# Score-tile placement in PSUM and order of masking and row maxima inside the shared attention helper `attend`

A Trainium2 kernel in Tile, reviewed for correctness before it was run.

## The reference

~~~python
import math
import jax, jax.numpy as jnp
from jax import lax
import numpy as np
D_MODEL = 1024
BATCH = 1
SEQ = 512
DEPTH = 2
MEM_LEN = 256
ROPE_THETA = 10000.0
EPS = 1e-6
Q_BLOCK = 128
MAX_POS_OFFSET = 4096
DIFF_HEADS = 8
DIFF_HEAD_DIM = 64
DIFF_V_DIM = 2 * DIFF_HEAD_DIM
DIFF_QK_W = DIFF_HEADS * 2 * DIFF_HEAD_DIM
DIFF_V_W = DIFF_HEADS * DIFF_V_DIM
MLA_HEADS = 8
MLA_Q_LORA = 384
MLA_KV_LORA = 256
MLA_NOPE_DIM = 64
MLA_ROPE_DIM = 32
MLA_V_DIM = 64
MLA_QK_DIM = MLA_NOPE_DIM + MLA_ROPE_DIM
MLA_V_W = MLA_HEADS * MLA_V_DIM
CROSS_HEADS = 4
CROSS_HEAD_DIM = 128
CROSS_W = CROSS_HEADS * CROSS_HEAD_DIM
N_BRANCHES = 3
D_FF = 4 * D_MODEL
IN_SIZES = (DIFF_QK_W, DIFF_QK_W, DIFF_V_W, MLA_Q_LORA, MLA_KV_LORA + MLA_ROPE_DIM, CROSS_W, N_BRANCHES * D_MODEL)
IN_WIDTH = sum(IN_SIZES)
kernel_name = "hybrid_diffattn_mla_memxattn_sqrelu"
def rmsnorm(x, gain):
    xf = x.astype(jnp.float32)
    y = xf * lax.rsqrt(jnp.mean(xf * xf, axis=-1, keepdims=True) + EPS)
    return (y * gain.astype(jnp.float32)).astype(x.dtype)
def rotary_tables(positions, dim):
    inv_freq = ROPE_THETA ** (-jnp.arange(0, dim, 2, dtype=jnp.float32) / dim)
    ang = positions.astype(jnp.float32)[..., None] * inv_freq
    return jnp.cos(ang), jnp.sin(ang)
def rotary(x, cos, sin):
    xf = x.astype(jnp.float32)
    x1, x2 = jnp.split(xf, 2, axis=-1)
    return jnp.concatenate([x1 * cos - x2 * sin, x2 * cos + x1 * sin], axis=-1).astype(x.dtype)
def causal_block_attention(q, k, v, scale):
    B, S, H, M, Dk = q.shape
    nb = S // Q_BLOCK
    qb = q.reshape(B, nb, Q_BLOCK, H, M, Dk).transpose(1, 0, 2, 3, 4, 5)
    key_pos = jnp.arange(S)
    def one_block(args):
        q_blk, blk = args
        s = jnp.einsum('bqhmd,bkhmd->bhmqk', q_blk, k).astype(jnp.float32) * scale
        q_pos = blk * Q_BLOCK + jnp.arange(Q_BLOCK)
        mask = key_pos[None, :] <= q_pos[:, None]
        s = jnp.where(mask, s, -jnp.inf)
        p = jax.nn.softmax(s, axis=-1).astype(v.dtype)
        return jnp.einsum('bhmqk,bkhd->bqhmd', p, v)
    out = lax.map(one_block, (qb, jnp.arange(nb)))
    return out.transpose(1, 0, 2, 3, 4, 5).reshape(B, S, H, M, v.shape[-1])
def diff_attention(q, k, v, q_gain, k_gain, lam_vecs, out_gain, cos, sin, layer_idx):
    B, S, _ = q.shape
    q = q.reshape(B, S, DIFF_HEADS, 2, DIFF_HEAD_DIM)
    k = k.reshape(B, S, DIFF_HEADS, 2, DIFF_HEAD_DIM)
    v = v.reshape(B, S, DIFF_HEADS, DIFF_V_DIM)
    c, s_ = cos[:, :, None, None, :], sin[:, :, None, None, :]
    q = rotary(rmsnorm(q, q_gain), c, s_)
    k = rotary(rmsnorm(k, k_gain), c, s_)
    o = causal_block_attention(q, k, v, DIFF_HEAD_DIM ** -0.5)
    lam_init = 0.8 - 0.6 * math.exp(-0.3 * layer_idx)
    lv = lam_vecs.astype(jnp.float32)
    lam = jnp.exp(jnp.sum(lv[0] * lv[1])) - jnp.exp(jnp.sum(lv[2] * lv[3])) + lam_init
    o = o[:, :, :, 0, :] - lam.astype(o.dtype) * o[:, :, :, 1, :]
    o = rmsnorm(o, out_gain) * (1.0 - lam_init)
    return o.reshape(B, S, DIFF_V_W)
def latent_attention(c_q, c_kv_kr, qa_gain, w_qb, kva_gain, w_kvb, q_gain, k_gain, cos, sin):
    B, S, _ = c_q.shape
    q = (rmsnorm(c_q, qa_gain) @ w_qb).reshape(B, S, MLA_HEADS, MLA_QK_DIM)
    q_nope, q_rope = jnp.split(q, [MLA_NOPE_DIM], axis=-1)
    q_rope = rotary(q_rope, cos[:, :, None, :], sin[:, :, None, :])
    c_kv, k_rope = jnp.split(c_kv_kr, [MLA_KV_LORA], axis=-1)
    kv = (rmsnorm(c_kv, kva_gain) @ w_kvb).reshape(B, S, MLA_HEADS, MLA_NOPE_DIM + MLA_V_DIM)
    k_nope, v = jnp.split(kv, [MLA_NOPE_DIM], axis=-1)
    k_rope = rotary(k_rope, cos, sin)
    k_rope = jnp.broadcast_to(k_rope[:, :, None, :], (B, S, MLA_HEADS, MLA_ROPE_DIM))
    q = rmsnorm(jnp.concatenate([q_nope, q_rope], axis=-1), q_gain)
    k = rmsnorm(jnp.concatenate([k_nope, k_rope], axis=-1), k_gain)
    o = causal_block_attention(q[:, :, :, None, :], k[:, :, :, None, :], v, MLA_QK_DIM ** -0.5)
    return o.reshape(B, S, MLA_V_W)
def memory_cross_attention(q, mem_n, w_mem_kv, q_gain, k_gain):
    B, S, _ = q.shape
    q = rmsnorm(q.reshape(B, S, CROSS_HEADS, CROSS_HEAD_DIM), q_gain)
    kv = (mem_n @ w_mem_kv).reshape(B, mem_n.shape[1], 2, CROSS_HEADS, CROSS_HEAD_DIM)
    k = rmsnorm(kv[:, :, 0], k_gain)
    v = kv[:, :, 1]
    s = jnp.einsum('bshd,bmhd->bhsm', q, k).astype(jnp.float32) * (CROSS_HEAD_DIM ** -0.5)
    p = jax.nn.softmax(s, axis=-1).astype(v.dtype)
    o = jnp.einsum('bhsm,bmhd->bshd', p, v)
    return o.reshape(B, S, CROSS_W)
def setup_inputs(seed: int = 0) -> dict:
    key = jax.random.key(seed)
    ks = iter(jax.random.split(key, 40))
    L = DEPTH
    def nrm(shape, fan_in, scale=1.0):
        return jax.random.normal(next(ks), shape, jnp.float32) * (scale * fan_in ** -0.5)
    def gain(shape):
        return 1.0 + 0.02 * jax.random.normal(next(ks), shape, jnp.float32)
    res_scale = (2 * DEPTH) ** -0.5
    x = jax.random.normal(next(ks), (BATCH, SEQ, D_MODEL), jnp.float32)
    mem = jax.random.normal(next(ks), (BATCH, MEM_LEN, D_MODEL), jnp.float32)
    offset = jax.random.randint(next(ks), (BATCH, 1), 0, MAX_POS_OFFSET, dtype=jnp.int32)
    positions = (offset + jnp.arange(SEQ, dtype=jnp.int32)[None, :]).astype(jnp.int32)
    return {
        "x": x,
        "mem": mem,
        "positions": positions,
        "g_mix": gain((L, D_MODEL)),
        "w_in": nrm((L, D_MODEL, IN_WIDTH), D_MODEL),
        "b_gate": 0.01 * jax.random.normal(next(ks), (L, N_BRANCHES * D_MODEL), jnp.float32),
        "diff_q_gain": gain((L, DIFF_HEAD_DIM)),
        "diff_k_gain": gain((L, DIFF_HEAD_DIM)),
        "diff_lambda": 0.1 * jax.random.normal(next(ks), (L, 4, DIFF_HEAD_DIM), jnp.float32),
        "diff_out_gain": gain((L, DIFF_V_DIM)),
        "w_diff_o": nrm((L, DIFF_V_W, D_MODEL), DIFF_V_W),
        "mla_qa_gain": gain((L, MLA_Q_LORA)),
        "w_mla_qb": nrm((L, MLA_Q_LORA, MLA_HEADS * MLA_QK_DIM), MLA_Q_LORA),
        "mla_kva_gain": gain((L, MLA_KV_LORA)),
        "w_mla_kvb": nrm((L, MLA_KV_LORA, MLA_HEADS * (MLA_NOPE_DIM + MLA_V_DIM)), MLA_KV_LORA),
        "mla_q_gain": gain((L, MLA_QK_DIM)),
        "mla_k_gain": gain((L, MLA_QK_DIM)),
        "w_mla_o": nrm((L, MLA_V_W, D_MODEL), MLA_V_W),
        "mem_gain": gain((L, D_MODEL)),
        "w_mem_kv": nrm((L, D_MODEL, 2 * CROSS_W), D_MODEL),
        "cross_q_gain": gain((L, CROSS_HEAD_DIM)),
        "cross_k_gain": gain((L, CROSS_HEAD_DIM)),
        "w_cross_o": nrm((L, CROSS_W, D_MODEL), CROSS_W),
        "w_out": nrm((L, D_MODEL, D_MODEL), D_MODEL, res_scale),
        "g_mlp": gain((L, D_MODEL)),
        "w_mlp1": nrm((L, D_MODEL, D_FF), D_MODEL),
        "w_mlp2": nrm((L, D_FF, D_MODEL), D_FF, res_scale),
    }
def reference(x, mem, positions, g_mix, w_in, b_gate, diff_q_gain, diff_k_gain, diff_lambda,
              diff_out_gain, w_diff_o, mla_qa_gain, w_mla_qb, mla_kva_gain, w_mla_kvb,
              mla_q_gain, mla_k_gain, w_mla_o, mem_gain, w_mem_kv, cross_q_gain, cross_k_gain,
              w_cross_o, w_out, g_mlp, w_mlp1, w_mlp2):
    B, S, D = x.shape
    cos_d, sin_d = rotary_tables(positions, DIFF_HEAD_DIM)
    cos_r, sin_r = rotary_tables(positions, MLA_ROPE_DIM)
    split_idx = np.cumsum(IN_SIZES)[:-1].tolist()
    for l in range(DEPTH):
        h = rmsnorm(x, g_mix[l])
        dq, dk, dv, c_q, c_kv_kr, xq, gate_logits = jnp.split(h @ w_in[l], split_idx, axis=-1)
        y_diff = diff_attention(dq, dk, dv, diff_q_gain[l], diff_k_gain[l], diff_lambda[l],
                                diff_out_gain[l], cos_d, sin_d, l) @ w_diff_o[l]
        y_mla = latent_attention(c_q, c_kv_kr, mla_qa_gain[l], w_mla_qb[l], mla_kva_gain[l],
                                 w_mla_kvb[l], mla_q_gain[l], mla_k_gain[l], cos_r, sin_r) @ w_mla_o[l]
        mem_n = rmsnorm(mem, mem_gain[l])
        y_mem = memory_cross_attention(xq, mem_n, w_mem_kv[l], cross_q_gain[l], cross_k_gain[l]) @ w_cross_o[l]
        gates = jax.nn.sigmoid((gate_logits + b_gate[l]).reshape(B, S, N_BRANCHES, D))
        merged = gates[:, :, 0] * y_diff + gates[:, :, 1] * y_mla + gates[:, :, 2] * y_mem
        x = x + merged @ w_out[l]
        u = rmsnorm(x, g_mlp[l]) @ w_mlp1[l]
        x = x + jnp.square(jax.nn.relu(u)) @ w_mlp2[l]
    return x
_drawn_inputs = setup_inputs
def setup_inputs(seed=0):
    import zlib
    import numpy as np
    out = dict(_drawn_inputs(seed))
    spreads = {}
    factors = {'g_mix': 5.893,
     'b_gate': 8.0,
     'diff_q_gain': 8.0,
     'diff_k_gain': 8.0,
     'diff_lambda': 4.553,
     'diff_out_gain': 8.0,
     'mla_qa_gain': 8.0,
     'mla_kva_gain': 8.0,
     'mla_q_gain': 8.0,
     'mla_k_gain': 8.0,
     'mem_gain': 8.0,
     'cross_q_gain': 8.0,
     'cross_k_gain': 8.0,
     'g_mlp': 3.511}
    for name, (base, spread) in spreads.items():
        noise = np.random.default_rng([zlib.crc32(name.encode()), seed]).standard_normal(out[name].shape)
        drawn = base * np.exp(spread * noise) if base else spread * noise
        out[name] = __import__('jax').numpy.asarray(drawn.astype(out[name].dtype))
    for name, factor in factors.items():
        out[name] = (out[name] * factor).astype(out[name].dtype)
    return out
~~~

## The kernel before

This version failed with a data race:

~~~text
PsumBankConflict: PSUM bank conflict (core 0): PE WRITE(pss709_3271) and the earlier PE WRITE(pss709_3271) both use PSUM bank 4, partitions 0-31, and nothing orders them: the earlier instruction is PE instruction #1677 and engine PE is only synchronized with PE instructions through #1663. PSUM collision: two Tensor Engine matmuls from different row tiles (stationary operands at SBUF partitions 0 and 64, tiling mode 64x128) write the same PSUM bank quadrant (partitions 0-127 and 0-127) without ordering. The PE array runs different row tiles of one tiling mode concurrently; on trn2 this is NRT error 1004 (PSUM_COLLISION) at 4 or more fp32 columns per matmul and silently wrong sums at 1-2 columns. Order the two with a semaphore wait, or put them on different banks. (neuron-cc's scheduler fences such pairs, in a pass concourse does not run; Tile serializes the accesses to each PSUM bank.)
Prior Instruction I-3273 :  PE Matmult out=[dt.float32@pss709_3271_set:[[512, 128], [1, 128]]] in=[dt.float32@B596_2701_set:[[512, 64], [1, 128]], dt.float32@B561_2493_set:[[512, 64], [1, 128]]] start_tensor_calc=True stop_tensor_calc=True tile_size=(64, 128) tile_position=(0, 0) 
Current Instruction I-3274 :  PE Matmult out=[dt.float32@pss709_3271_set+128:[[512, 128], [1, 128]]] in=[dt.float32@B596_2701_set+32768:[[512, 64], [1, 128]], dt.float32@B561_2493_set+32768:[[512, 64], [1, 128]]] start_tensor_calc=True stop_tensor_calc=True tile_size=(64, 128) tile_position=(64, 0)  update:S[PE_49]+=2
~~~

Parts that the change does not touch are left out, as marked.

~~~python
import math
from contextlib import ExitStack
import concourse.bass as bass
import concourse.tile as tile
from concourse import mybir
from concourse.masks import make_causal_mask, make_identity
from concourse._compat import with_exitstack
F32 = mybir.dt.float32
F32R = mybir.dt.float32r
AF = mybir.ActivationFunctionType
ALU = mybir.AluOpType
AX = mybir.AxisListType
P = 128
S = 512
NT = S // P
D = 1024
KT = D // P
L = 2
MEM = 256
EPS = 1e-6
NEG = -1.0e30
C_MIX, C_MLP, C_MEM, C_B, C_QA, C_KVA, C_DO, C_MQ, C_MK, C_CQ, C_CK, C_N = 0, 8, 16, 24, 48, 51, 53, 54, 55, 56, 57, 58
INV_FREQ_BITS = [
# ... lines 24 to 28 left out
TWO_PI = [6.3125, -0.029296875, -1.9073486328125e-05, 1.2516975402832031e-06, 3.958120942115784e-09,
          1.0913936421275139e-11, -6.536993168992922e-13]
MAGIC = 12582912.0
# ... lines 32 to 34 left out
def merge(att, gemm):
    out, n, m = [], len(att), len(gemm)
    j = 0
    for i, a in enumerate(att):
        out.append(a)
        while j < m and j * n < (i + 1) * m:
            out.append(gemm[j])
            j += 1
# ... lines 43 to 45 left out
def tile_trunk(ctx: ExitStack, tc: tile.TileContext, x_t, mem_t, mem_n, pos, ifr, gcol, grow, w_ck, w_cq, w_kvb, w_qb,
               w_mem, w_xq, w_d, w_g, w_oc, w_om, w_od, w_out, w_1, w_2, out):
    nc = tc.nc
    V, A, G, T = nc.vector, nc.scalar, nc.gpsimd, nc.tensor
    def pool(name, bufs, **kw):
        return ctx.enter_context(tc.tile_pool(name=name, bufs=bufs, **kw))
    RB, NB = 3, 3
# ... lines 53 to 57 left out
    PS = {n: pool("ps_" + n, b, space=bass.MemoryType.PSUM) for n, b in (("acc", 2), ("s", 3), ("tp", 2), ("o", 1))}
# ... lines 59 to 63 left out
    def tl(which, dt=F32):
        return pools[which].tile([P, 512], dt, tag=which, name=nm(which))
    def ps(which):
        return PS[which].tile([P, 512], F32, tag="ps" + which, name=nm("ps" + which))
    def ct(name, shape, dt=F32):
        return cst.tile(shape, dt, tag=name, name=name)
    def small(tag, n, bufs=2):
        return sm.tile([P, n], F32, tag=tag, name=nm(tag), bufs=bufs)
# ... lines 72 to 187 left out
    xs_dram = dram.tile([D, S], F32, name="xs_dram")
# ... lines 189 to 206 left out
    def row_stats(sqs):
# ... lines 208 to 215 left out
        R = sm.tile([P, 512], F32, tag="R", name=nm("R"), bufs=1)
# ... lines 217 to 223 left out
    def chunk256(units_of, h_of, ntok, done):
        state = {}
        def part(u):
            def fn(w):
# ... lines 228 to 230 left out
                for tp in range(ntok // 2):
                    for kk in range(4):
                        k = 4 * u + kk
                        for ti in range(2):
                            o = state["ps"][tp][:, ti * 256:(ti + 1) * 256]
                            mm3(o, hh(k, 2 * tp + ti), (w[0][0][:, kk, :], w[0][1][:, kk, :]), k == 0 and ti == 0, k == KT - 1 and ti == 1)
                    if u == 1:
                        done(tp, state["ps"][tp])
            return fn
        return [Entry(part(u), [units_of[:, 4 * u:4 * u + 4, :]]) for u in range(2)]
    def layer(l):
        col = lambda c, n=P: gc[:n, l, c:c + 1]
        s = {}
        def build_rope():
            for qk in range(2):
                a = sm.tile([P, NT, 64], F32, tag=f"ra{qk}", name=nm("ra"), bufs=1)
                b = sm.tile([P, NT, 64], F32, tag=f"rb{qk}", name=nm("rb"), bufs=1)
# ... lines 248 to 332 left out
                rsq(f[:, :4], e[:, :4], 4)
                yv = y.rearrange("p (g d) -> p g d", d=128)
                V.tensor_tensor(out=yv, in0=yv, in1=f[:, :4].unsqueeze(2).broadcast_to([P, 4, 128]), op=ALU.mult)
                tp_ = ps("tp")
                for h in range(2):
                    for t in range(2):
                        T.transpose(tp_[:, h * 256 + t * P:h * 256 + (t + 1) * P], in_=yv[:, t * 2 + h, :], identity=ident)
                for h in range(2):
                    scaled_any(s["xq", c][h][:, tp * 256:(tp + 1) * 256], tp_[:, h * 256:(h + 1) * 256], col(C_CQ))
            return chunk256(w_xq[l, c], x_h, 4, done)
        def ck_item(w):
            q4 = [ps("acc"), ps("acc"), ps("s"), ps("s")]
            k = 0
            for u in range(3):
                for kk in range((3, 3, 2)[u]):
                    for t in range(NT):
                        mm3(q4[t][:, :288], tok(s["h"], k, t), (w[u][0][:, kk, :], w[u][1][:, kk, :]), k == 0, k == KT - 1)
                    k += 1
            ssk = small("ssk", 4)
            ctok = []
            for t in range(NT):
                c = tl("O")
                A.activation(out=c[:, :288], in_=q4[t][:, :288], func=AF.Copy)
                z = tl("scr")
                A.activation(out=z[:, :256], in_=c[:, :256], func=AF.Square, accum_out=ssk[:, t:t + 1])
                ctok.append(c)
            ckv = []
            for i in range(2):
                tp_ = ps("tp")
                for t in range(NT):
                    T.transpose(tp_[:, t * P:(t + 1) * P], in_=ctok[t][:, i * P:(i + 1) * P], identity=ident)
                hi, lo = tl("B", F32R), tl("B", F32R)
                split_scaled(hi, lo, tp_, col(C_KVA + i))
                ckv.append((hi, lo))
            s["ckv"] = ckv
            c = small("ckvc", 4)
            V.scalar_tensor_tensor(out=c, in0=ssk, scalar=1.0 / 256, in1=s["epsx"], op0=ALU.mult, op1=ALU.add)
            skv = small("skv", 4)
            rsq(skv, c, 4)
            s["skv"] = skv
            wk = small("wk", 4)
            V.tensor_tensor(out=wk, in0=c, in1=skv, op=ALU.mult)
            V.tensor_tensor(out=wk, in0=wk, in1=s["r"], op=ALU.mult)
            epsk = small("epsk", 4)
            V.tensor_scalar(epsk, c, EPS, None, ALU.mult)
            s["epsk"] = epsk
            kr, kb = small("kr", 128, 1), small("kb", 128, 1)
            krv, kbv = kr.rearrange("p (t d) -> p t d", t=NT), kb.rearrange("p (t d) -> p t d", t=NT)
            for t in range(NT):
                V.tensor_scalar(krv[:, t, :], ctok[t][:, 256:288], wk[:, t:t + 1], None, ALU.mult)
            V.tensor_tensor(out=kbv, in0=krv, in1=krv, op=ALU.mult)
            ssr = small("ssr", 4)
            V.tensor_reduce(out=ssr, in_=kbv, axis=AX.X, op=ALU.add)
            s["ssr"] = ssr
            swap = krv.rearrange("p t (b d) -> p t b d", b=2)[:, :, ::-1, :]
            V.tensor_tensor(out=kbv.rearrange("p t (b d) -> p t b d", b=2), in0=swap, in1=bm.rearrange("p t (b d) -> p t b d", b=2), op=ALU.mult)
            V.tensor_tensor(out=krv, in0=krv, in1=am, op=ALU.mult)
            V.tensor_tensor(out=krv, in0=krv, in1=kbv, op=ALU.add)
            s["kr"] = krv
        def cq_item(i):
            def fn(w):
                q = ps("acc")
                for k in range(KT):
                    mm3(q, (w[0][0][:, k, :], w[0][1][:, k, :]), s["h"][k], k == 0, k == KT - 1)
                hi, lo = tl("B", F32R), tl("B", F32R)
                split_scaled(hi, lo, q, col(C_QA + i))
                if i == 0:
                    s["cq"] = []
                    s["sqq"] = new_sqs()
                    A.activation(out=s["sqq"], in_=q, func=AF.Square)
                else:
                    z = tl("scr")
                    A.activation(out=z, in_=q, func=AF.Square)
                    V.tensor_tensor(out=s["sqq"], in0=s["sqq"], in1=z, op=ALU.add)
                s["cq"].append((hi, lo))
                if i == 2:
                    t_ = tok_sums(s["sqq"])
                    e = small("eq96", 4)
                    V.scalar_tensor_tensor(out=e, in0=t_[:, :NT], scalar=1.0 / 384, in1=s["epsx"], op0=ALU.mult, op1=ALU.add)
                    V.tensor_scalar(e, e, 96.0 * EPS, None, ALU.mult)
                    s["eq96"] = e
            return Entry(fn, [w_cq[l, i]])
        def heads_T(src, dst, gcolumn):
            for h in range(4):
                tp_ = ps("tp")
                for t in range(NT):
                    T.transpose(tp_[:96, t * P:(t + 1) * P], in_=src[t][:, h * 96:(h + 1) * 96], identity=ident)
                o = tl("B")
                scaled_any(o[:96, :], tp_[:96, :], gcolumn)
                dst.append(o)
        def kvb_item(hf):
            def fn(w):
                kn = [tl("O") for _ in range(2)]
                vv = [tl("B") for _ in range(2)]
                kc = []
                for t in range(NT):
                    q = ps("acc")
                    for k in range(2):
                        mm3(q, tok(s["ckv"], k, t), (w[0][0][:, k, :], w[0][1][:, k, :]), k == 0, k == 1)
                    sl = slice((t % 2) * 256, (t % 2 + 1) * 256)
                    A.activation(out=kn[t // 2][:, sl], in_=q[:, :256], func=AF.Copy)
                    V.tensor_scalar(vv[t // 2][:, sl], q[:, 256:512], s["skv"][:, t:t + 1], None, ALU.mult)
                for tp in range(2):
                    z = tl("scr")
                    A.activation(out=z, in_=kn[tp], func=AF.Square)
                    ss = small("ss", 8, 4)
                    V.tensor_reduce(out=ss, in_=z.rearrange("p (g d) -> p g d", d=64), axis=AX.X, op=ALU.add)
                    ssv = ss.rearrange("p (t h) -> p t h", t=2)
                    bc = lambda a: a[:, 2 * tp:2 * tp + 2].unsqueeze(2).broadcast_to([P, 2, 4])
                    V.tensor_tensor(out=ssv, in0=ssv, in1=bc(s["ssr"]), op=ALU.add)
                    V.scalar_tensor_tensor(out=ssv, in0=ssv, scalar=1.0 / 96, in1=bc(s["epsk"]), op0=ALU.mult, op1=ALU.add)
                    f = small("f", 8, 4)
                    rsq(f, ss, 8)
                    for ti in range(2):
                        t = 2 * tp + ti
                        c = tl("O")
                        cv = c[:, :384].rearrange("p (h d) -> p h d", h=4)
                        fh = f[:, ti * 4:ti * 4 + 4].unsqueeze(2)
                        V.tensor_tensor(out=cv[:, :, 0:64], in0=kn[tp][:, ti * 256:(ti + 1) * 256].rearrange("p (h d) -> p h d", h=4),
                                        in1=fh.broadcast_to([P, 4, 64]), op=ALU.mult)
                        V.tensor_tensor(out=cv[:, :, 64:96], in0=s["kr"][:, t, :].unsqueeze(1).broadcast_to([P, 4, 32]),
                                        in1=fh.broadcast_to([P, 4, 32]), op=ALU.mult)
                        kc.append(c)
                s["kT", hf], s["v", hf] = [], vv
                heads_T(kc, s["kT", hf], col(C_MK, 96))
            return Entry(fn, [w_kvb[l, hf]])
        def qb_item(hf):
            def fn(w):
                qt = []
                for t in range(NT):
                    q = ps("acc")
                    for k in range(3):
                        wu, kk = (w[0], k) if k < 2 else (w[1], 0)
                        mm3(q[:, :384], tok(s["cq"], k, t), (wu[0][:, kk, :], wu[1][:, kk, :]), k == 0, k == 2)
                    c = tl("O")
                    A.activation(out=c[:, :384], in_=q[:, :384], func=AF.Copy)
                    z = tl("scr")
                    A.activation(out=z[:, :384], in_=c[:, :384], func=AF.Square)
                    ss = small("ss", 8, 4)
                    V.tensor_reduce(out=ss[:, :4], in_=z[:, :384].rearrange("p (h d) -> p h d", h=4), axis=AX.X, op=ALU.add)
                    e = small("e", 8, 4)
                    V.tensor_scalar(e[:, :4], ss[:, :4], s["eq96"][:, t:t + 1], None, ALU.add)
                    f = small("f", 8, 4)
                    rsq(f[:, :4], e[:, :4], 4)
                    cv = c[:, :384].rearrange("p (h d) -> p h d", h=4)
                    x = cv[:, :, 64:96].rearrange("p h (b d) -> p h b d", b=2)
                    rt = sm.tile([P, 128], F32, tag="rt", name=nm("rt"), bufs=2)
                    rv = rt.rearrange("p (h b d) -> p h b d", h=4, b=2)
                    tab = lambda a: a[:, t, :].rearrange("p (b d) -> p b d", b=2).unsqueeze(1).broadcast_to([P, 4, 2, 16])
                    V.tensor_tensor(out=rv, in0=x[:, :, ::-1, :], in1=tab(bm), op=ALU.mult)
                    V.tensor_tensor(out=x, in0=x, in1=tab(am), op=ALU.mult)
                    V.tensor_tensor(out=x, in0=x, in1=rv, op=ALU.add)
                    V.tensor_tensor(out=cv, in0=cv, in1=f[:, :4].unsqueeze(2).broadcast_to([P, 4, 96]), op=ALU.mult)
                    qt.append(c)
                s["qT", hf] = []
                heads_T(qt, s["qT", hf], col(C_MQ, 96))
            return Entry(fn, [w_qb[l, hf][:, 0:2, :], w_qb[l, hf][:, 2:3, :]])
        def diff_chunk(p, c):
            def done(tp, q):
                if tp == 0:
                    s["d", p, c] = [tl("B") for _ in range(2)]
                dst = s["d", p, c]
                if c == 2:
                    for ti in range(2):
                        t = 2 * tp + ti
                        A.activation(out=dst[tp][:, ti * 256:(ti + 1) * 256], in_=q[:, ti * 256:(ti + 1) * 256], func=AF.Copy, scale=s["r"][:, t:t + 1])
                    return
                y = tl("scr")
                A.activation(out=y, in_=q, func=AF.Copy)
                z = tl("scr")
                A.activation(out=z, in_=y, func=AF.Square)
                ss = small("ss", 8, 4)
                V.tensor_reduce(out=ss, in_=z.rearrange("p (g d) -> p g d", d=64), axis=AX.X, op=ALU.add)
                e = small("e", 8, 4)
                sv, ev = (a.rearrange("p (t g) -> p t g", t=2) for a in (ss, e))
                bc = lambda a: a[:, 2 * tp:2 * tp + 2].unsqueeze(2).broadcast_to([P, 2, 4])
                if c == 0:
                    V.tensor_tensor(out=ev, in0=sv, in1=bc(s["ex64"]), op=ALU.add)
                else:
                    V.scalar_tensor_tensor(out=ev, in0=sv, scalar=1.0 / 64, in1=bc(s["epsx"]), op0=ALU.mult, op1=ALU.add)
                f = small("f", 8, 4)
                rsq(f, e, 8)
                a_, b_ = s["rope", c]
                for ti in range(2):
                    yv = y[:, ti * 256:(ti + 1) * 256].rearrange("p (g b d) -> p g b d", g=4, b=2)
                    zv = z[:, ti * 256:(ti + 1) * 256].rearrange("p (g b d) -> p g b d", g=4, b=2)
                    tab = lambda a: a[:, 2 * tp + ti, :].rearrange("p (b d) -> p b d", b=2).unsqueeze(1).broadcast_to([P, 4, 2, 32])
                    V.tensor_tensor(out=zv, in0=yv[:, :, ::-1, :], in1=tab(b_), op=ALU.mult)
                    V.tensor_tensor(out=yv, in0=yv, in1=tab(a_), op=ALU.mult)
                V.tensor_tensor(out=y, in0=y, in1=z, op=ALU.add)
                yg = y.rearrange("p (g d) -> p g d", d=64)
                V.tensor_tensor(out=yg, in0=yg, in1=f.unsqueeze(2).broadcast_to([P, 8, 64]), op=ALU.mult)
                tp_ = ps("tp")
                for h in range(2):
                    for t in range(2):
                        T.transpose(tp_[:, h * 256 + t * P:h * 256 + (t + 1) * P], in_=y[:, t * 256 + h * P:t * 256 + (h + 1) * P], identity=ident)
                for h in range(2):
                    copy_any(dst[h][:, tp * 256:(tp + 1) * 256], tp_[:, h * 256:(h + 1) * 256])
            return chunk256(w_d[l, c, p], x_h, 4, done)
        def attend(N, qk, causal, o_out, ssum, vs, diff):
            if N <= 256:
                b = ps("s")
                sv = [b[:, m * N:(m + 1) * N] for m in range(2)]
                both = b[:, :2 * N].rearrange("p (m n) -> p m n", m=2)
            else:
                sv = [ps("s")[:, :N] for _ in range(2)]
                both = None
            nmx = small("nmx", 2, 6)
            for m in range(2):
                T.matmul(sv[m], lhsT=qk[m][0], rhs=qk[m][1], start=True, stop=True)
            if both is not None:
                if causal:
                    dg = both[:, :, N - P:N]
                    V.tensor_tensor(out=dg, in0=dg, in1=mask.unsqueeze(1).broadcast_to([P, 2, P]), op=ALU.add)
                V.tensor_reduce(out=nmx, in_=both, axis=AX.X, op=ALU.max, negate=True)
            else:
                for m in range(2):
                    dg = sv[m][:, N - P:N]
                    V.tensor_tensor(out=dg, in0=dg, in1=mask, op=ALU.add)
                    V.tensor_reduce(out=nmx[:, m:m + 1], in_=sv[m], axis=AX.X, op=ALU.max, negate=True)
            pt = p_p.tile([P, 2, 512], F32, tag="P", name=nm("P"))
            for m in range(2):
                A.activation(out=pt[:, m, :N], in_=sv[m], func=AF.Exp, bias=nmx[:, m:m + 1], accum_out=ssum[m])
            nb = N // P
            if diff:
                c = small("c", 1, 4)
                V.reciprocal(out=c, in_=ssum[1])
                V.scalar_tensor_tensor(out=c, in0=ssum[0], scalar=neglam[:, l:l + 1], in1=c, op0=ALU.mult, op1=ALU.mult)
                V.scalar_tensor_tensor(out=pt[:, 0, :N], in0=pt[:, 1, :N], scalar=c, in1=pt[:, 0, :N], op0=ALU.mult, op1=ALU.add)
            blocks = [(m, j) for m in range(1 if diff else 2) for j in range(nb)]
            for i in range(0, len(blocks), 4):
                bl = blocks[i:i + 4]
                tp_ = ps("tp")
                for n, (m, j) in enumerate(bl):
                    T.transpose(tp_[:, n * P:(n + 1) * P], in_=pt[:, m, j * P:(j + 1) * P], identity=ident)
                w = tl("PT")
                copy_any(w[:, :len(bl) * P], tp_[:, :len(bl) * P])
                for n, (m, j) in enumerate(bl):
                    T.matmul(o_out[m], lhsT=w[:, n * P:(n + 1) * P], rhs=vs[m](j), start=j == 0, stop=j == nb - 1)
        def o_finish(o, f, ng, gain, key):
            on = tl("scr")
            V.tensor_tensor(out=on.rearrange("p (g d) -> p g d", g=ng), in0=o.rearrange("p (g d) -> p g d", g=ng),
                            in1=f.unsqueeze(2).broadcast_to([P, ng, 512 // ng]), op=ALU.mult)
            tp_ = ps("tp")
            for t in range(NT):
                T.transpose(tp_[:, t * P:(t + 1) * P], in_=on[:, t * P:(t + 1) * P], identity=ident)
            hi, lo = tl("O", F32R), tl("O", F32R)
            if gain is None:
                split_into(hi, lo, tp_)
            else:
                split_scaled(hi, lo, tp_, gain)
            s.setdefault(key, []).append((hi, lo))
        def cross_att(h):
            c, hh = h // 2, h % 2
            es = []
            def unit(qp):
                def fn(w):
                    if qp == 0:
                        s["co"], s["cs"] = ps("o"), small("osum", 8, 3)
                    qs = [2 * qp, 2 * qp + 1]
                    kk = s["mk"][c][:, hh * 256:(hh + 1) * 256]
                    vf = lambda j: s["mv"][c][:, j * 256 + hh * P:j * 256 + (hh + 1) * P]
                    attend(256, [(s["xq", c][hh][:, q * P:(q + 1) * P], kk) for q in qs], False,
                           [s["co"][:, q * P:(q + 1) * P] for q in qs], [s["cs"][:, q:q + 1] for q in qs], [vf, vf], False)
                    if qp == 1:
                        f = small("of", 8, 3)
                        V.reciprocal(out=f[:, :4], in_=s["cs"][:, :4])
                        o_finish(s["co"], f[:, :4], 4, None, "oc")
                return Entry(fn)
            return [unit(0), unit(1)]
        def mla_att(hp):
            hf, h0 = hp // 2, (hp % 2) * 2
            def unit(qi):
                def fn(w):
                    if qi == 0:
                        s["co"], s["cs"] = ps("o"), small("osum", 8, 3)
                    N = P * (qi + 1)
                    o, cs = s["co"], s["cs"]
                    qk = [(s["qT", hf][h0 + m][:96, qi * P:(qi + 1) * P], s["kT", hf][h0 + m][:96, :N]) for m in range(2)]
                    vs = [(lambda j, m=m: s["v", hf][j // 2][:, (j % 2) * 256 + (h0 + m) * 64:(j % 2) * 256 + (h0 + m + 1) * 64]) for m in range(2)]
                    attend(N, qk, True, [o[:, qi * P + m * 64:qi * P + (m + 1) * 64] for m in range(2)],
                           [cs[:, qi * 2 + m:qi * 2 + m + 1] for m in range(2)], vs, False)
                    if qi == NT - 1:
                        f = small("of", 8, 3)
                        V.reciprocal(out=f, in_=cs)
                        o_finish(o, f, 8, None, "om")
                return Entry(fn)
            return [unit(q) for q in range(NT)]
        def diff_att(h):
            p, hh = h // 2, h % 2
            def unit(qi):
                def fn(w):
                    if qi == 0:
                        s["co"], s["cs"] = ps("o"), small("osum", 8, 3)
                    N = P * (qi + 1)
                    o, cs = s["co"], s["cs"].rearrange("p (m q) -> p m q", m=2)
                    q_, k_, v_ = (s["d", p, c] for c in range(3))
                    qk = [(q_[hh][m * 64:(m + 1) * 64, qi * P:(qi + 1) * P], k_[hh][m * 64:(m + 1) * 64, :N]) for m in range(2)]
                    vf = lambda j: v_[j // 2][:, (j % 2) * 256 + hh * P:(j % 2) * 256 + (hh + 1) * P]
                    attend(N, qk, True, [o[:, qi * P:(qi + 1) * P]], [cs[:, m, qi:qi + 1] for m in range(2)], [vf], True)
                    if qi == NT - 1:
                        z = tl("scr")
                        A.activation(out=z, in_=o, func=AF.Square)
                        ss = small("ss", 8, 4)
                        V.tensor_reduce(out=ss[:, :4], in_=z.rearrange("p (g d) -> p g d", g=4), axis=AX.X, op=ALU.add)
                        e = small("e", 8, 4)
                        V.tensor_tensor(out=e[:, :4], in0=cs[:, 0, :], in1=cs[:, 0, :], op=ALU.mult)
                        V.scalar_tensor_tensor(out=e[:, :4], in0=e[:, :4], scalar=128.0 * EPS, in1=ss[:, :4], op0=ALU.mult, op1=ALU.add)
                        f = small("of", 8, 3)
                        rsq(f[:, :4], e[:, :4], 4)
                        o_finish(o, f[:, :4], 4, dgain[:, l:l + 1], "od")
                return Entry(fn)
            return [unit(q) for q in range(NT)]
        def gate_item(b, ft, where):
            def fn(w):
                q = ps("acc")
                for k in range(KT):
                    mm3(q, (w[0][0][:, k, :], w[0][1][:, k, :]), s["h"][k], k == 0, k == KT - 1)
                t = tl("scr")
                V.tensor_tensor(out=t, in0=q, in1=s["R"], op=ALU.mult)
                g = tl(where)
                A.activation(out=g, in_=t, func=AF.Tanh, scale=0.5, bias=hb[:, l, b * 8 + ft:b * 8 + ft + 1])
                s["g", b, ft] = g
            return Entry(fn, [w_g[l, b * 8 + ft]])
        def y_mix(q, b, ft, first):
            g = s["g", b, ft]
            if first:
                s["m", ft] = tl("X")
                V.scalar_tensor_tensor(out=s["m", ft], in0=g, scalar=1.0, in1=q, op0=ALU.add, op1=ALU.mult)
            else:
                z = tl("scr")
                V.scalar_tensor_tensor(out=z, in0=g, scalar=1.0, in1=q, op0=ALU.add, op1=ALU.mult)
                V.tensor_tensor(out=s["m", ft], in0=s["m", ft], in1=z, op=ALU.add)
        def y4_item(w_o, key, b, fp, first):
            def fn(w):
                for i in range(2):
                    q = ps("acc")
                    for k in range(4):
                        mm3(q, (w[0][0][:, i * 4 + k, :], w[0][1][:, i * 4 + k, :]), s[key][k], k == 0, k == 3)
                    y_mix(q, b, 2 * fp + i, first)
            return Entry(fn, [w_o[l, fp]])
        def y8_item(ft):
            def fn(w):
                q = ps("acc")
                for k in range(KT):
                    mm3(q, (w[0][0][:, k, :], w[0][1][:, k, :]), s["od"][k], k == 0, k == KT - 1)
                y_mix(q, 0, ft, False)
                hi, lo = tl("H", F32R), tl("H", F32R)
                split_into(hi, lo, s["m", ft])
                s.setdefault("mg", []).append((hi, lo))
                xt = tl("X")
                nc.sync.dma_start(out=xt, in_=(x_t if l == 0 else xs_dram)[ft * P:(ft + 1) * P, :])
                s.setdefault("x", []).append(xt)
            return Entry(fn, [w_od[l, ft]])
        def out_item(ft):
            def fn(w):
                if ft == 0:
                    s["sq2"] = new_sqs()
                    s["h2"] = []
                q = ps("acc")
                for k in range(KT):
                    mm3(q, (w[0][0][:, k, :], w[0][1][:, k, :]), s["mg"][k], k == 0, k == KT - 1)
                xt = s["x"][ft]
                V.scalar_tensor_tensor(out=xt, in0=q, scalar=0.5, in1=xt, op0=ALU.mult, op1=ALU.add)
                s["h2"].append(feed(l, ft, xt, C_MLP, "O", s["sq2"]))
                if ft == KT - 1:
                    _, _, s["R2"] = row_stats(s["sq2"])
            return Entry(fn, [w_out[l, ft]])
        def u_item(qr, j):
            def fn(w):
                q = ps("acc")
                for k in range(KT):
                    mm3(q, (w[0][0][:, k, :], w[0][1][:, k, :]), s["h2"][k], k == 0, k == KT - 1)
                z = tl("scr")
                V.scalar_tensor_tensor(out=z, in0=q, scalar=0.0, in1=s["R2"], op0=ALU.max, op1=ALU.mult)
                hi, lo = (tl("H" if qr % 2 == 0 else "B", F32R) for _ in range(2))
                A.activation(out=hi, in_=z, func=AF.Square)
                A.activation(out=z, in_=z, func=AF.Square)
                V.tensor_tensor(out=lo, in0=z, in1=hi, op=ALU.subtract)
                s.setdefault(("u", qr), []).append((hi, lo))
            return Entry(fn, [w_1[l, qr * 8 + j]])
        def w2_item(qr, ft):
            def fn(w):
                q = ps("acc")
                for k in range(KT):
                    mm3(q, (w[0][0][:, k, :], w[0][1][:, k, :]), s["u", qr][k], k == 0, k == KT - 1)
                xt = s["x"][ft]
                V.tensor_tensor(out=xt, in0=q, in1=xt, op=ALU.add)
                if qr < 3:
                    return
                if l == L - 1:
                    nc.sync.dma_start(out=out[ft * P:(ft + 1) * P, :], in_=xt)
                    return
                if ft == 0:
                    st["sqs"], st["h"] = new_sqs(), []
                st["h"].append(feed(l + 1, ft, xt, C_MIX, "H", st["sqs"]))
                nc.sync.dma_start(out=xs_dram[ft * P:(ft + 1) * P, :], in_=xt)
            return Entry(fn, [w_2[l, qr, ft]])
        def gy4(w_o, key, b, first):
            r = []
            for fp in range(4):
                r += [gate_item(b, 2 * fp, "G"), gate_item(b, 2 * fp + 1, "G"), y4_item(w_o, key, b, fp, first)]
            return r
        def dpair(p):
            return diff_chunk(p, 0) + diff_chunk(p, 1) + diff_chunk(p, 2)
        e = [Entry(lambda w: begin())]
        if l == 0:
            e.append(Entry(lambda w: mem_stats()))
        e.append(Entry(mem_begin))
        e += xq_chunk(0) + xq_chunk(1)
        for c in range(4):
            e += mem_chunk(c)
        e += merge(sum([cross_att(h) for h in range(4)], []),
                   [Entry(ck_item, [w_ck[l][:, 0:3, :], w_ck[l][:, 3:6, :], w_ck[l][:, 6:8, :]])] + [cq_item(i) for i in range(3)] + [kvb_item(0), qb_item(0)])
        e += merge(mla_att(0) + mla_att(1), [kvb_item(1)] + gy4(w_oc, "oc", 2, True)[:6] + [qb_item(1)])
        e += merge(mla_att(2) + mla_att(3), dpair(0) + gy4(w_oc, "oc", 2, True)[6:])
        e += merge(diff_att(0) + diff_att(1), dpair(1))
        e += merge(diff_att(2) + diff_att(3), dpair(2) + gy4(w_om, "om", 1, False))
        e += merge(diff_att(4) + diff_att(5), dpair(3))
        e += merge(diff_att(6) + diff_att(7), [gate_item(0, ft, "B") for ft in range(KT)])
# ... lines 753 to 763 left out
    def load_raw():
        ap = units[len(raws)]
        a, b = ap.shape[1], ap.shape[2]
        t = pw_raw.tile([P, 1024], F32, tag="wraw", name=nm("wraw"))
        nc.sync.dma_start(out=t[:, :a * b].rearrange("p (a b) -> p a b", a=a), in_=ap)
        raws.append((t, a, b))
    def do_split():
        t, a, b = raws[len(splits)]
        hi = pw_hi.tile([P, 1024], F32R, tag="whi", name=nm("whi"))
        lo = pw_lo.tile([P, 1024], F32R, tag="wlo", name=nm("wlo"))
# ... lines 774 to 785 left out
_INS = ["x_t", "mem_t", "mem_n", "pos", "ifr", "gcol", "grow", "w_ck", "w_cq", "w_kvb", "w_qb", "w_mem", "w_xq", "w_d", "w_g",
# ... lines 787 to 832 left out
def kernel(**inputs):
# ... lines 834 to 841 left out
    for name in _INS:
        a = data[name]
        arrays[f"in_{name}_dram"] = a
        args.append(nc.dram_tensor(f"in_{name}_dram", a.shape, _mybir.dt.from_np(a.dtype), kind="ExternalInput").ap())
    args.append(nc.dram_tensor("out_0_dram", (D, S), _mybir.dt.float32, kind="ExternalOutput").ap())
# ... lines 847 to 852 left out
~~~

## The change

The helper `attend` serves cross, latent and differential attention. For differential attention the two 64-wide maps contract over SBUF partitions 0-63 and 64-127, so each map now gets a PSUM score tile of its own at every key length, while the other kinds still pack both maps into one tile when `N <= 256`. In the two-tile path both diagonal blocks are masked first and the two row maxima follow, which puts an instruction between each mask write and the reduction that reads it.

~~~diff
--- before.py
+++ after.py
@@ -529,9 +529,9 @@
                 for h in range(2):
                     copy_any(dst[h][:, tp * 256:(tp + 1) * 256], tp_[:, h * 256:(h + 1) * 256])
             return chunk256(w_d[l, c, p], x_h, 4, done)
         def attend(N, qk, causal, o_out, ssum, vs, diff):
-            if N <= 256:
+            if N <= 256 and not diff:
                 b = ps("s")
                 sv = [b[:, m * N:(m + 1) * N] for m in range(2)]
                 both = b[:, :2 * N].rearrange("p (m n) -> p m n", m=2)
             else:
@@ -548,8 +548,9 @@
             else:
                 for m in range(2):
                     dg = sv[m][:, N - P:N]
                     V.tensor_tensor(out=dg, in0=dg, in1=mask, op=ALU.add)
+                for m in range(2):
                     V.tensor_reduce(out=nmx[:, m:m + 1], in_=sv[m], axis=AX.X, op=ALU.max, negate=True)
             pt = p_p.tile([P, 2, 512], F32, tag="P", name=nm("P"))
             for m in range(2):
                 A.activation(out=pt[:, m, :N], in_=sv[m], func=AF.Exp, bias=nmx[:, m:m + 1], accum_out=ssum[m])
~~~

## The check

The check is the build for the chip, then a run in the instruction-level simulator with its race detector on. The run must end, and the outputs must be finite and agree with the reference within bounds. The ways it can end:

A. it passes
B. a data race: two accesses to the same memory (SBUF, PSUM or DRAM) that nothing orders, a PSUM bank conflict among them
C. a semaphore race: a wait that different increments can meet, or an increment or clear that is not ordered with a wait and can change what the wait sees
D. deadlock or hang: instructions wait on each other for ever, whether the build finds the cycle, the simulator stops, or the run times out
E. NaN or inf turns up in an output or on the way
F. wrong values: finite, but they differ from the reference by more than the check allows
G. a read of memory that was never written or still holds another tile's data, or an access out of bounds
H. the build refuses the kernel: no space, an operand or instruction that the hardware rules do not allow, or a check of the builder such as low-precision accumulation
I. the chip stops the program with an error

## The review, before the run

**The reported conflict.** For differential heads, `q_[hh][m * 64:(m + 1) * 64, ...]` puts map 0 on row tile 0 and map 1 on row tile 64. The Trainium skill's PSUM page says that TensorE writes from different row tiles into one bank and quadrant collide. PE program order alone therefore does not protect a shared bank.

With `if N <= 256 and not diff:`, the N=128 and N=256 differential units take `sv = [ps("s")[:, :N] for _ in range(2)]`. Each tile is [P, 512] fp32, which is 2 KiB or one whole bank. The N=384 and N=512 units already took that path.

**Reuse of a bank by the other row tile.** This place deserves the least trust. Pool `s` has three slots, and in simple rotation the units use (a,b), (c,a), (b,c). Bank a is then written by row tile 0 in one unit and by row tile 64 in the next.

The second write needs slot a to be released. Its last reader is `A.activation(out=pt[:, m, :N], in_=sv[m], func=AF.Exp, ...)`, so PE must wait for ACT. That activation waits for the maximum on VectorE, which comes after the mask add, which waited for the first matmul. The chain PE, DVE, ACT, PE consists of semaphore waits, so the second write is ordered.

**Other matmuls from partial rows.** MLA contracts 96 rows from partition 0 in both maps, so there is a single row tile. In layer 0 those packed scores come before the first differential unit, and the earlier run got past them. Cross attention, the `T.transpose` calls in view, the value products and the visible `mm3` calls contract 128 rows. No other pair starting at 0 and 64 is visible.

**Banks and slots.** The pools take acc 2 + s 3 + tp 2 + o 1 = 8 banks, unchanged. A differential unit holds two `s` slots, and its own chain to the exponentials needs no third. The next unit's second tile waits only for this unit's first exponential, which depends on matmuls already issued, so no cycle forms. `ck_item` also takes two `s` tiles, but in the cross-attention phase, before any differential unit of its layer. No SBUF pool changes.

**Mask and maxima.** `dg = sv[m][:, N - P:N]` is the diagonal block; at N=128 it is the whole tile. Both adds precede both reductions, and each reduction writes its own column of `nmx`. Each add has one PSUM input and one SBUF input. The packed branch, still used by MLA, is untouched.

**Uninitialised reads.** Only columns `:N` of each score tile are read, and the matmul writes them all. `pt[:, m, :N]` is written for both maps before the combination. Nothing reads beyond N.

**Accumulation.** Each score matmul is a complete group. The differential value product has one group per query block, `start=j == 0` to `stop=j == nb - 1`, one after another in bank `o`. A later start clears bits only and leaves finished columns alone.

**Numerics.** The combination gives `s0 * (p0 - lam * p1)`. The norm adds `128.0 * EPS` times `cs[:, 0, :]` squared, which matches that factor. The score scale is folded into q through `ex64`. Row maxima are subtracted before Exp, and each causal row keeps its diagonal key, so no sum is zero. Scores and value products use fp32 operands; projections use the hi/lo split through `mm3`.

**What remains open.** The earlier run stopped at its first differential score pair. The rest of differential attention, `y8_item`, the MLP and layer 1 have no simulator evidence yet. Read in order, their indices and phases fit: `dpair(p)` finishes a phase before `diff_att(2p)`, and `om` is complete before `gy4(w_om, ...)`. The rotary tables and `feed` are partly hidden, so a value error there cannot be excluded. The large gains make the softmax sharp, which leaves less room in the bounds.

Chances: A 77%, B 7%, C 1%, D 2%, E 1%, F 8%, G 2%, H 1%, I 1%.

Forecast: A

## The result

The version passed the check.

## Why

**The two maps of a differential unit.** This decides the case, and the earlier run shows it. There the second matmul wrote `pss709_3271_set+128`, in the same tile as the first, with stationary operands at partitions 0 and 64. The offset of 128 is `b[:, m * N:(m + 1) * N]` with m=1 and N=128, so this is a `qi == 0` differential unit in the packed branch. The tool found the pair unordered: PE "is only synchronized with PE instructions through #1663".

With `if N <= 256 and not diff:`, such a unit takes `sv = [ps("s")[:, :N] for _ in range(2)]`. Each tile is 512 fp32 columns, one whole bank, so the row tiles at 0 and 64 may run at once without sharing a bank.

A guard that excluded only N=128 would have left the fault in. At N=256 the packed tile puts map 0 in columns 0-255 and map 1 in 256-511, still one bank (not run).

**A bank that changes row tile between units.** With two tiles per unit and three `s` slots, a bank can hold map 0 first and map 1 later. The last reader of the old tile is the `AF.Exp` activation over `sv[m]`. It needs the row maximum, which needs the mask add, which needs the old matmul. The new matmul waits for the slot and thus for that chain across engines. A bare PE-to-PE succession, as in the earlier version, would not have been enough.

**Slots.** acc 2, s 3, tp 2 and o 1 fill all eight banks, as before. A differential unit needs two `s` tiles, and none of its reads of a score tile depends on a later unit. The next unit's second tile waits for an exponential whose inputs are already issued.

**Which callers reach the two-tile path.** That path masks without testing `causal`. Cross attention calls `attend(256, ..., False, ...)` with `diff` False, so it stays packed, where `if causal:` skips the mask. Differential and latent attention both pass True.

Sending every kind through the two-tile path would also have cleared the bank conflict. It would then have added a causal mask to the last 128 memory keys of cross attention: finite, wrong values (not run).

**Order of masks and maxima.** Both `V.tensor_tensor(out=dg, in0=dg, in1=mask, op=ALU.add)` writes now precede both reductions in the code. Each reduction reads its own bank and writes its own column of `nmx`, so the values do not depend on this order as long as each add precedes its own reduction.

**Reads and sums.** The score matmul writes all of `[:, :N]`, and the add, the maximum and the exponential read no further. The combination forms `s0 * (p0 - lam * p1)`. The later term `128.0 * EPS` times `cs[:, 0, :]` squared carries the same factor into the norm.

**Not settled.** Two edits were made together, so no run shows whether the guard alone would pass or whether the reordering matters to the check. The pass gives no margin against the bounds. The earlier run stopped at the conflict, so it gives no simulator evidence for the code that follows it.

## On a chip

The Trainium skill's PSUM page says that two row tiles of one tiling mode writing one bank and quadrant at the same time raise error 1004 at 4 or more fp32 columns, or give silently wrong sums at 1-2, so this hazard exists on silicon as well as in the detector. The code keeps the two maps of a differential unit on separate banks, but no chip run is shown: actual engine timing, the accuracy of the chip's `Exp` and `Tanh` tables, and the error against the reference there stay open.

## The review in hindsight

The forecast was right. The deciding step was to go beyond the new guard to "Reuse of a bank by the other row tile" and close it with the chain from matmul through mask, maximum and exponential back to PE. Separate tiles in one unit alone would not have settled the rotation over three slots.

One real gap remains. The review notes that "The packed branch, still used by MLA, is untouched" and checks the mask's columns, but never remarks that the two-tile branch masks without testing `causal`. The change reroutes callers between two branches that differ in more than allocation. Cross attention is safe because its N is 256 and its `diff` argument is False, and its call of `attend` shows both.

The statement that the earlier run "stopped at its first differential score pair" is an inference. The tool output shows a differential pair at N=128 but does not name the head. The inference is plausible, since every head begins with a pair of that shape, and the review rests on it when it says which code had no simulator evidence.

## What to carry to other kernels

When matmuls contract over fewer than 128 rows, note the start partition of each stationary operand: two different row tiles of one tiling mode must not share a PSUM bank and quadrant without a wait or an explicit drain, even though both run on PE in program order and write disjoint columns. After moving them to separate banks, check the next use of each bank too, and name the cross-engine chain that orders it. When a guard sends callers down another branch, compare everything else the two branches do, such as a mask applied under a condition in one and always in the other.
